# A change to a kernel

A Trainium2 kernel in Tile. Each change is traced through the code before it is run; then its result is given, and at the end why.

## The inputs

From the reference program:

~~~python
D_MODEL = 1024
BATCH = 1
SEQ = 512
DEPTH = 1
CHUNK = 64
GM_GROUPS = 8
GM_GROUP_DIM = D_MODEL // GM_GROUPS
GM_WIDTH = GM_GROUPS * GM_GROUP_DIM
GM_BLOCK = 128
DN_HEADS = 8
DN_DK = 128
DN_DV = 128
DN_KEY = DN_HEADS * DN_DK
DN_VAL = DN_HEADS * DN_DV
DN_CONV = 4
MOE_GROUPS = 4
MOE_EXPERTS_PER_GROUP = 8
N_EXPERTS = MOE_GROUPS * MOE_EXPERTS_PER_GROUP
MOE_TOPK = 2
D_EXPERT = D_MODEL // 2
MOE_BLOCK = 128
LN_EPS = 1e-5
RMS_EPS = 1e-6
L2_EPS = 1e-6
DEEPNORM_ALPHA = (2 * DEPTH) ** 0.25
DEEPNORM_BETA = (8 * DEPTH) ** -0.25
IN_SIZES = (2 * GM_WIDTH, 2 * DN_KEY + DN_VAL, DN_VAL, DN_HEADS, DN_HEADS, D_MODEL, D_MODEL)
IN_WIDTH = 2 * GM_WIDTH + 2 * DN_KEY + 2 * DN_VAL + 2 * DN_HEADS + 2 * D_MODEL
kernel_name = "hybrid_gmlp_gdn_hiermoe_deepnorm"
~~~

The reference program's inputs, by name, type and shape:

~~~text
x: float32 [1, 512, 1024]
ln_in_g: float32 [1024]
ln_in_b: float32 [1024]
w_in: float32 [1, 1024, 8208]
b_in: float32 [1, 8208]
gm_ln_g: float32 [1, 1024]
gm_ln_b: float32 [1, 1024]
gm_w_s: float32 [1, 8, 128, 128]
gm_b_s: float32 [1, 8, 128]
dn_conv_w: float32 [1, 4, 3072]
dn_a_log: float32 [1, 8]
dn_dt_bias: float32 [1, 8]
dn_norm_w: float32 [1, 128]
w_pa: float32 [1, 1024, 1024]
w_pb: float32 [1, 1024, 1024]
w_o: float32 [1, 1024, 1024]
ln1_g: float32 [1, 1024]
ln1_b: float32 [1, 1024]
w_rg: float32 [1, 1024, 4]
b_rg: float32 [1, 4]
w_re: float32 [1, 1024, 32]
b_re: float32 [1, 32]
w1: float32 [1, 32, 1024, 512]
w3: float32 [1, 32, 1024, 512]
w2: float32 [1, 32, 512, 1024]
ln2_g: float32 [1, 1024]
ln2_b: float32 [1, 1024]
~~~

## The kernel

This version passes the check below. Parts that the changes do not touch are left out, as marked.

~~~python
import math
from contextlib import ExitStack
import concourse.bass as bass
import concourse.tile as tile
from concourse import mybir
from concourse.bass import ds
F32 = mybir.dt.float32
F32R = mybir.dt.float32r
BF = mybir.dt.bfloat16
F16 = mybir.dt.float16
I32 = mybir.dt.int32
AF = mybir.ActivationFunctionType
OP = mybir.AluOpType
AX = mybir.AxisListType
ET = mybir.EngineType
PSUM = bass.MemoryType.PSUM
DRAM = bass.MemoryType.DRAM
T, D, NT, KD, H = 512, 1024, 4, 8, 8
E, FE = 32, 512
NP = 2
NB = 32 + 64 * NP
NA = 64
# ... lines 23 to 30 left out
OOB = 1e4
# ... lines 32 to 38 left out
def bc(ap, n, at):
    dims = [list(d) for d in ap.ap]
    dims.insert(at, [0, n])
    return bass.AP(tensor=ap.tensor, offset=ap.offset, ap=dims)
# ... lines 43 to 51 left out
class Rec:
    OUTS = ("out", "accum_out")
    def __init__(self, nc):
        self.nc, self.ops, self.rank, self.after, self.notes, self.psum = nc, [], 0, None, {}, set()
# ... lines 56 to 58 left out
    def add(self, attr, eng, name, args, kw):
        op = Op(eng, name, args, kw)
        op.attr, op.rank = attr, self.rank
        op.after = self.after if eng in self.after_on else None
        aps = [(k not in self.OUTS and not (i == 0 and "out" not in kw), x)
               for i, (k, x) in enumerate([(None, x) for x in args] + list(kw.items()))
# ... lines 65 to 67 left out
        self.psum.update(x.tensor.name for _, x in aps if isinstance(x, bass.AP) and x.space == PSUM)
        op.wide = False
        op.cost, op.late = self.cost(op)
# ... lines 71 to 73 left out
    def hull(x):
        if isinstance(x, Lazy) or x.space != DRAM:
# ... lines 76 to 80 left out
    def cost(self, op):
# ... lines 82 to 90 left out
        column = any(isinstance(x, bass.AP) and x.space != DRAM and x.shape[-1] == 1
# ... lines 92 to 122 left out
        if n < 16:
            d = 1010 if any(x is OP.pow for x in op.kw.values()) else 205
# ... lines 125 to 127 left out
    def order(self):
        ops = self.ops
        last = {}
        for i, op in enumerate(ops):
            op.i, op.deps, op.outs = i, set() if op.after is None else {op.after.i}, []
# ... lines 133 to 153 left out
        while len(out) < len(ops):
            best = None
            for e, w in waiting.items():
                if w:
                    t = max(free[e], min(ready[o.i] for o in w))
                    if best is None or t < best[0]:
# ... lines 160 to 169 left out
            if e == "PE":
                if op.wide != wide and wide is not None:
# ... lines 172 to 176 left out
            for j in op.outs:
                o = ops[j]
                if op.name == "dma_start" or o.eng != e:
                    lat = op.late + (0 if op.name == "dma_start" else 60)
                else:
                    lat = op.cost if e == "PE" else op.late + 30
# ... lines 183 to 196 left out
        self.ops, self.rank, self.after, self.notes = [], 0, None, {}
# ... lines 198 to 202 left out
class Lazy:
    def __init__(self, old, make):
        self.make, self.tensor, self.ap, self.offset, self.dtype, self.x = make, old.tensor, old.ap, old.offset, F32R, None
    def get(self):
        if self.x is None:
# ... lines 208 to 212 left out
    def tile(self, shape, dt, name, tag=None):
        t, n = self.tiles.setdefault(tag or name, ([], [0]))
        if len(t) < self.bufs:
            t.append(self.pool.tile(shape, dt, name=name, **({"tag": tag} if tag else {})))
        n[0] += 1
        x = t[(n[0] - 1) % self.bufs]
        if list(x.shape) == list(shape):
            return x
        dims, step = [], 1
        for d in reversed(shape[1:]):
            dims.insert(0, [step, d])
            step *= d
        return bass.AP(tensor=x.tensor, offset=x.offset, ap=[[list(x.ap[0])[0], shape[0]]] + dims)
class K:
    def __init__(self, nc, tc, a):
        self.nc, self.tc, self.a, self.pre = nc, tc, a, {}
    def consts(self, S, M, W):
# ... lines 230 to 232 left out
        def new(name, shape, dt=F32):
            keep = name in ("ident", "mhalf", "ones")
            c[name] = (S if keep else M).tile(shape, dt, name=name)
            return c[name]
        def iota(pool, name, shape, pat, base, cm):
            t = pool.tile(shape, F32, name=name)
            g.iota(t, pattern=pat, base=base, channel_multiplier=cm, allow_small_or_imprecise_dtypes=True)
            return t
        nc.scalar.dma_start(out=new("cols", [128, NCOLS]), in_=a["cols"])
        d = iota(W, "iota_d", [128, 128], [[1, 128]], 0, -1)
        v.tensor_scalar(new("ident", [128, 128]), d, 0.0, None, op0=OP.is_equal)
        v.memset(new("mhalf", [128, 8]), -0.5)
        yield
        nc.after, nc.after_on = self.norms[1], ("ACT",)
# ... lines 247 to 253 left out
        g.iota(p, pattern=[[0, 1]], base=0, channel_multiplier=1)
        j = W.tile([128, 128], I32, name="iota_j")
        g.iota(j, pattern=[[1, 128]], base=0, channel_multiplier=0)
# ... lines 257 to 267 left out
        v.tensor_scalar(new("blk8", [128, 128]), jf, pf, None, op0=OP.is_equal)
# ... lines 269 to 272 left out
        i8 = iota(W, "i8", [128, 8], [[1, 8]], 0, 0)
        v.tensor_scalar(new("del8", [128, 8]), i8, q7, None, op0=OP.is_equal)
        for b, m in ((3, 32), (4, 32), (5, 64)):
            pb, pf, jf = fields(b, m)
            if b == 3:
                v.tensor_scalar(new("blk8c", [128, 32]), jf[:, 0:32], pf, None, op0=OP.is_equal)
# ... lines 279 to 282 left out
            v.tensor_scalar(new("lev%d" % b, [128, m]), jf[:, 0:m], pf, od, op0=OP.is_equal, op1=OP.mult)
        for name, b, n, m in (("in32", 5, 4, 128), ("in64", 6, 2, 128), ("half", 5, 2, 64)):
            _, pf, _ = fields(b, m)
            v.tensor_scalar(new(name, [128, n]), i8[:, 0:n], pf, None, op0=OP.is_equal)
        def iota(name, shape, pat, base, cm):
            t = S.tile(shape, F32, name=name)
            g.iota(t, pattern=pat, base=base, channel_multiplier=cm, allow_small_or_imprecise_dtypes=True)
# ... lines 290 to 292 left out
        iota("iota", [128, NB], [[1, NB]], 0, 0)
        iota("rev", [128, 4], [[-1, 4]], 4, 0)
        iota("seq", [128, E], [[1, 4], [4, 8]], 0, 0)
        q = c["seq"].rearrange("p (g j) -> p g j", g=4)
        v.tensor_scalar(c["seq"], c["seq"], 8.0 + 1.0 / 64, None, op0=OP.mult)
        v.tensor_scalar(q[:, 0:NPRE, 0:1], q[:, 0:NPRE, 0:1], -1e4, 1e3, op0=OP.add, op1=OP.mult)
        iota("apart", [128, E], [[385, 4], [96, 8]], 1288, 0)
# ... lines 300 to 306 left out
        iota("tok", [128, 2 * NT], [[1, 2], [256, NT]], -4 * T, 2)
# ... lines 308 to 310 left out
    def ln_stats(self, P, x, nm):
        nc, v = self.nc, self.nc.vector
        st = P.tile([128, 2, 6], F32, name="st" + nm)
        for i in range(2):
            v.bn_stats(out=st[:, i], in_=x[:, i * 512:(i + 1) * 512])
        return self.ln_finish(P, st, nm)
    def ln_finish(self, P, st, nm):
        nc, v = self.nc, self.nc.vector
        mv = P.tile([128, 2], F32, name="mv" + nm)
        v.bn_aggr(out=mv, in_=st)
        ve = P.tile([128, 1], F32, name="ve" + nm)
        v.tensor_scalar(ve, mv[:, 1:2], LN_EPS, None, op0=OP.add)
        rs = P.tile([128, 1], F32, name="rs" + nm)
        nc.gpsimd.tensor_tensor(out=rs, in0=ve, in1=self.c["mhalf"][:, 0:1], op=OP.pow)
        nm_ = P.tile([128, 1], F32, name="nm" + nm)
        v.scalar_tensor_tensor(out=nm_, in0=mv[:, 0:1], scalar=-1.0, in1=rs, op0=OP.mult, op1=OP.mult)
        return rs, nm_
    def chunk(self, src, shape, to=None, ahead=100):
# ... lines 329 to 336 left out
    def column(self, idx):
        return self.chunk(self.a["wt"][idx], [128, KD, 128])
    def load_big(self, src, cond=None):
        raw = self.raws[self.nraw % len(self.raws)]
        self.nraw += 1
        kw = {} if cond is None else {"cond": cond}
        self.loaded = self.nc.sync.dma_start(out=raw, in_=src, **kw)
        return raw
    def add_raws(self, pool, n):
        for i in range(n):
            self.raws.append(pool.tile([128, 2048], F32, name="raw%d" % len(self.raws)))
    def split(self, hi, lo, src):
        return self.nc.scalar.copy(out=hi, in_=src), self.nc.vector.tensor_sub(out=lo, in0=src, in1=hi)
    def mm3(self, ps, ks, group=1, first=True, final=True):
        n, last = 0 if first else 1, 3 * len(ks) - (1 if first else 0)
        last = last if final else -1
        for g in range(0, len(ks), group):
            kg = ks[g:g + group]
            for x, y in [p for (lh, ll), (rh, rl) in kg for p in ((lh, rh), (ll, rh))] + \
                        [(lh, rl) for (lh, ll), (rh, rl) in kg]:
                self.nc.tensor.matmul(ps, x, y, start=n == 0, stop=n == last)
                n += 1
    def proj(self, idx, act=None):
        if act is None:
            act = [(self.hTh[:, k], self.hTl[:, k]) for k in range(KD)]
        hi, lo = self.pre.pop(idx) if idx in self.pre else self.column(idx)
        ps = self.pd.tile([128, T], F32, name="pd", tag="pd")
        self.nc.rank += 1
        self.mm3(ps, [((hi[:, k], lo[:, k]), act[k]) for k in range(KD)])
        self.nc.rank -= 1
        return ps
    def tr4(self, ps, src):
        for j in range(4):
            self.nc.tensor.transpose(ps[:, j], src[:, j], self.c["ident"])
    def norm_in(self, xs, W, P):
        nc, a, c = self.nc, self.a, self.c
        self.norms = []
        for t, x in enumerate(xs):
            nc.sync.dma_start(out=x, in_=a["x"][t * 128:(t + 1) * 128, :])
        for t, x in enumerate(xs):
            nc.rank = 2 * t - (1 if t == 1 else 0)
            self.st_in.append(self.ln_stats(self.keep, x, "i%d" % t))
        for t, x in enumerate(xs):
            rs, nm = self.st_in[t]
            nc.rank = 2 * t
            for q in range(2):
                sl = slice(q * 512, (q + 1) * 512)
                self.norms.append(nc.scalar.activation(out=x[:, sl], in_=x[:, sl], func=AF.Identity, bias=nm, scale=rs))
                ps = P[t % 2].tile([128, 4, 128], F32, name="psi", tag=("g2", "pd")[t % 2])
                self.tr4(ps, x[:, sl].rearrange("p (j n) -> p j n", j=4))
                f = W.tile([128, 4, 128], F32, name="f")
                for j in range(4):
                    k = q * 4 + j
                    g, b = (c["cols"][:, i + k:i + k + 1] for i in (C_LNG, C_LNB))
                    if q:
                        nc.vector.tensor_scalar(f[:, j], ps[:, j], g, b, op0=OP.mult, op1=OP.add)
                    else:
                        nc.scalar.activation(out=f[:, j], in_=ps[:, j], func=AF.Identity, bias=b, scale=g)
                sl = (slice(None), slice(q * 4, q * 4 + 4), slice(t * 128, (t + 1) * 128))
                self.split(self.hTh[sl], self.hTl[sl], f)
    def decay(self, W, P, S):
# ... lines 398 to 400 left out
        ps = self.pd.tile([128, T], F32, name="pd", tag="pd")
        nc.rank += 1
        for k in range(0, KD, 4):
            for y in (self.hTh, self.hTl):
                for j in range(4):
                    nc.tensor.matmul(ps[32 * j:32 * j + 32], raw[:, k + j, 0:32], y[:, k + j].bitcast(F32),
                                     start=k == 0 and y is self.hTh, stop=k == 4 and y is self.hTl)
# ... lines 408 to 411 left out
        v.tensor_scalar(ab, ps, c["cols"][:, C_AB:C_AB + 1], None, op0=OP.add)
        pt = P.tile([128, NT, 16], F32, name="pt", tag="g2")
# ... lines 414 to 453 left out
        pg = P.tile([128, 2, NT * H], F32, name="pg", tag="g2")
# ... lines 455 to 468 left out
        gt = P.tile([NT * H, 128], F32, name="pgt", tag="g2")
# ... lines 470 to 488 left out
    def gmlp(self, S, W, P, PV, between):
# ... lines 490 to 501 left out
        nc.after = None
# ... lines 503 to 505 left out
        for n in range(2):
            pss = [PV.tile([128, 512], F32, name="pv%d" % t, tag="pv%d" % t) for t in range(NT)]
            for kc in range(4):
                hi, lo = self.chunk(a["wv"][n, kc], [128, 2, 512], part[kc] if n == 0 else part[kc - 2] if kc > 1 else None,
                                    nc.rank - 2 * kc - 1)
                for k2 in range(2):
                    k = kc * 2 + k2
                    for t in range(NT):
                        tk = slice(t * 128, (t + 1) * 128)
                        for i, (x, y) in enumerate(((self.hTh, hi), (self.hTh, lo), (self.hTl, hi))):
# ... lines 516 to 527 left out
        for g in range(8):
# ... lines 529 to 531 left out
            ps = P.tile([128, NT, 128], F32, name="psp", tag="g2")
            for t in range(NT):
                nc.tensor.matmul(ps[:, t], vt[t][:, g * 128:(g + 1) * 128], ws[:, g], start=True, stop=True)
            y = W.tile([128, NT, 128], F32, name="ya")
            v.tensor_tensor(out=y, in0=ps, in1=bc(rows[R_BS][:, g * 128:(g + 1) * 128], NT, 1), op=OP.add)
# ... lines 537 to 539 left out
        raw = self.wraw.tile([128, KD, 128], F32, name="raw")
        nc.sync.dma_start(out=raw, in_=a["wt"][0])
        self.pre = {0: raw, 9: self.column(9), 10: self.column(10)}
        nc.after = gelu
        between()
        for i in range(8):
# ... lines 546 to 548 left out
            pa = self.proj(10 + 2 * i, [(yh[:, k], yl[:, k]) for k in range(KD)])
            v.scalar_tensor_tensor(out=self.m1[i], in0=tg, scalar=1.0, in1=pa, op0=OP.add, op1=OP.mult)
    def conv(self, W, ps, tileno, bcol, out):
        nc, c = self.nc, self.c
        col = lambda i: c["cols"][:, i:i + 1]
        xp = self.xp[self.nxp % 2]
        self.nxp += 1
        nc.scalar.activation(out=xp[:, 3:515], in_=ps, func=AF.Identity, bias=col(bcol))
        cw = C_CONV + 4 * tileno
        acc = W.tile([128, T], F32, name="acc")
        nc.scalar.activation(out=acc, in_=xp[:, 3:515], func=AF.Copy, scale=col(cw + 3))
        for j in (2, 1, 0):
            nc.vector.scalar_tensor_tensor(out=acc, in0=xp[:, j:j + 512], scalar=col(cw + j), in1=acc,
# ... lines 562 to 657 left out
    def chain(self, s, W, W1, PF, PW, PS):
# ... lines 659 to 726 left out
        for j in range(4):
            if j:
# ... lines 729 to 731 left out
                R = W.tile([128, 128], F32, name="R")
# ... lines 733 to 736 left out
            else:
                R = vb[:, 0]
# ... lines 739 to 802 left out
    def residual(self, S, W):
        nc, a = self.nc, self.a
        for t in range(NT):
            x = self.h1s[t]
# ... lines 807 to 809 left out
        for row, op in ((R_LIG, OP.mult), (R_LIB, OP.add)):
# ... lines 811 to 813 left out
            for t in range(NT):
                nc.vector.tensor_tensor(out=self.h1s[t], in0=self.h1s[t], in1=g, op=op)
    def router_weights(self, S, W, P):
        nc, c, a = self.nc, self.c, self.a
        self.wr = wr = S.tile([128, KD, 36], F32, name="wr")
        self.lc = lc = self.keep.tile([128, 2, KD], F32, name="lc")
        nc.scalar.dma_start(out=wr, in_=a["wr"])
        nc.scalar.dma_start(out=lc, in_=a["l1c"])
        wb = W.tile([128, KD, 36], F32, name="wb")
        nc.gpsimd.tensor_tensor(out=wb, in0=wr, in1=bc(lc[:, 1], 36, 2), op=OP.mult)
        nc.gpsimd.tensor_tensor(out=wr, in0=wr, in1=bc(lc[:, 0], 36, 2), op=OP.mult)
        pw = P.tile([128, 72], F32, name="pw")
        ws = W.tile([128, 2, 36], F32, name="ws")
        for i, w in enumerate((wr, wb)):
# ... lines 828 to 832 left out
    def out_ln1(self, S, W, PO, PT, lg, h1_dram, router):
# ... lines 834 to 836 left out
        for n in range(2):
            wo.append([])
            for kc in range(2):
                raw = self.load_big(a["wo"][n, kc])
                with self.tc.high_priority(offset=(self.tc.cur_priority - self.p_merge) * (n == 0)):
                    if n == kc == 0:
                        x = [self.first[:, i] for i in range(2)]
# ... lines 844 to 861 left out
        def half(t, n):
            r, sl, ps = self.h1s[t], slice(n * 512, (n + 1) * 512), banks[t, n]
            if n == 0:
                sts[t] = W.tile([128, 2, 6], F32, name="st1%d" % (t % 2))
            with self.tc.high_priority():
                v.scalar_tensor_tensor(out=r[:, sl], in0=ps, scalar=0.5, in1=r[:, sl], op0=OP.mult, op1=OP.add)
                v.bn_stats(out=sts[t][:, n], in_=r[:, sl])
                ps = PT.tile([128, 4, 128], F32, name="ph", tag="ph%d" % n)
                self.tr4(ps, r[:, sl].rearrange("p (j n) -> p j n", j=4))
                x = W.tile([128, 4, 128], F32, name="rT%d%d" % (n, t % 2))
                act.copy(out=x, in_=ps)
# ... lines 873 to 878 left out
        for t in range(NT):
            tk = slice(t * 128, (t + 1) * 128)
            r = self.h1s[t]
            for n in range(1 if t < 2 else 0, 2):
                product(t, n, [0, 1])
                half(t, n)
            rT, st = rTs[t], sts[t]
            with self.tc.high_priority():
                for k in range(KD):
                    nc.tensor.matmul(lps[:, t], rT[k // 4][:, k % 4], self.wr[:, k, :], start=k == 0, stop=k == KD - 1)
                rs, nm = self.ln_finish(W, st, "1")
                bt = W.tile([128, 36], F32, name="bt")
                v.scalar_tensor_tensor(out=bt, in0=self.sw[:, 0], scalar=nm, in1=self.sw[:, 1], op0=OP.mult, op1=OP.add)
                v.scalar_tensor_tensor(out=lg[:, t], in0=lps[:, t], scalar=rs, in1=bt, op0=OP.mult, op1=OP.add)
                router.tile(t)
                if t == 1:
                    router.order()
                    router.place(0)
                if t:
                    router.place(t)
# ... lines 899 to 904 stand in the diff
        free = [self.raws[(self.nraw + i) % n] for i in range(n)]
        half = [x[:, i * D:(i + 1) * D] for x in free[:8] for i in range(2)]
        self.h1f, (g, b, self.l2g, self.l2b), self.ys = half[0:4], half[4:8], half[8:16]
        self.raws, self.nraw = free[8:], 0
        for i, y in enumerate(self.ys):
            sl = slice(i * 128, (i + 1) * 128)
            x = nc.sync.dma_start(out=y, in_=y_dram[sl, :])
            if i == 0:
                self.behind(x, stores)
            nc.sync.dma_start(out=yo[sl, :], in_=y)
        for t in range(NT):
            nc.sync.dma_start(out=self.h1f[t], in_=h1_dram[t * 128:(t + 1) * 128, :])
        for x, row in ((g, R_L1G), (b, R_L1B), (self.l2g, R_L2G), (self.l2b, R_L2B)):
            nc.sync.dma_start(out=x, in_=row_bc(a["rows"], row))
        for x in (g, b):
            nc.scalar.activation(out=x, in_=x, func=AF.Copy, scale=ALPHA)
        for x in self.h1f:
            nc.vector.tensor_tensor(out=x, in0=x, in1=g, op=OP.mult)
# ... lines 923 to 928 left out
            for k in range(2):
                y = self.ys[2 * t + k]
                nc.sync.dma_start(out=y, in_=yo.rearrange("(t p k) n -> t k p n", p=128, k=2)[t, k])
                v.scalar_tensor_tensor(out=f, in0=y, scalar=r.g[:, t, k:k + 1], in1=f, op0=OP.mult, op1=OP.add)
            rs, nm = self.ln_stats(W, f, "2")
            act.activation(out=f, in_=f, func=AF.Identity, bias=nm, scale=rs)
            v.tensor_tensor(out=f, in0=f, in1=self.l2g, op=OP.mult)
            v.tensor_tensor(out=f, in0=f, in1=self.l2b, op=OP.add)
            self.behind(nc.sync.dma_start(out=a["out"][t * 128:(t + 1) * 128, :], in_=f), self.stores)
    def behind(self, x, others):
        for y in others:
            self.tc.add_manual_dep(x.ins, y.ins.name, mybir.DependencyInfo(
                mybir.DependencyClass.Sync, mybir.DependencyReason.DATA), reason="rows of the output")
class Router:
    def __init__(self, nc, tc, S, W, P, cst, lg, persist):
        self.nc, self.tc, self.S, self.W, self.P, self.cst, self.lg, self.persist = nc, tc, S, W, P, cst, lg, persist
        self.gm = S.tile([128, NT, 1], F32, name="gm")
        self.v8 = S.tile([128, NT, 8], F32, name="v8")
# ... lines 947 to 956 stand in the diff
        nc, W, cst = self.nc, self.W, self.cst
        v = nc.vector
        gl = self.lg[:, t, 0:4]
        gm = self.gm[:, t]
        v.tensor_reduce(out=gm, in_=gl, axis=AX.X, op=OP.max)
        sc = W.tile([128, 4], F32, name="sc")
        v.scalar_tensor_tensor(out=sc, in0=gl, scalar=gm, in1=cst["rev"], op0=OP.is_ge, op1=OP.mult)
        mx = W.tile([128, 1], F32, name="mx")
        v.tensor_reduce(out=mx, in_=sc, axis=AX.X, op=OP.max)
        ng = W.tile([128, 4], F32, name="ng")
        v.tensor_scalar(ng, sc, mx, -1e30, op0=OP.not_equal, op1=OP.mult)
        lm = W.tile([128, E], F32, name="lm")
        v.tensor_tensor(out=lm.rearrange("p (g e) -> p g e", g=4), in0=bc(ng, 8, 2),
                        in1=self.lg[:, t, 4:36].rearrange("p (g e) -> p g e", g=4), op=OP.add)
        v8 = self.v8[:, t]
        v.max(out=v8, in_=lm)
        e8 = W.tile([128, 8], mybir.dt.uint32, name="e8")
        v.max_index(out=e8, in_max=v8, in_values=lm)
        ef = self.ek[:, :, t]
        v.tensor_copy(out=ef, in_=e8[:, 0:2])
    def order(self):
        nc, W, cst, v, g = self.nc, self.W, self.cst, self.nc.vector, self.nc.gpsimd
        for t in range(2):
            q = W.tile([128, 2, E], BF, name="oq")
            v.tensor_tensor(out=q, in0=bc(cst["iota"][:, 0:E], 2, 1), in1=bc(self.ek[:, :, t], E, 2), op=OP.is_equal)
            for k in range(2):
                nc.tensor.matmul(self.cps[:, NT], cst["ones_bf"], q[:, k], start=t + k == 0, stop=t + k == 2)
        gj = lambda x: x.rearrange("p (g j) -> p g j", g=4)
        f = W.tile([128, E], F32, name="of_")
        v.tensor_scalar(f, self.cps[:, NT], 0.0, None, op0=OP.is_gt)
        v.memset(gj(f)[:, 0:NPRE, 0:1], 1.0)
        sc = W.tile([128, E], F32, name="os_")
        v.scalar_tensor_tensor(out=sc, in0=self.cps[:, NT], scalar=64.0, in1=cst["apart"], op0=OP.mult, op1=OP.add)
# ... lines 990 to 996 left out
        v.tensor_tensor(out=gj(lt), in0=gj(sc), in1=bc(mn, 8, 2), op=OP.is_equal)
        v.scalar_tensor_tensor(out=lt, in0=sc, scalar=1e6, in1=lt, op0=OP.is_lt, op1=OP.mult)
        v.tensor_tensor(out=f, in0=f, in1=cst["seq"], op=OP.mult)
        v.tensor_tensor(out=f, in0=f, in1=cst["apart"], op=OP.add)
        v.tensor_tensor(out=f, in0=f, in1=self.cps[:, NT], op=OP.subtract)
        v.scalar_tensor_tensor(out=f, in0=lt, scalar=4096.0, in1=f, op0=OP.mult, op1=OP.add)
        eq = W.tile([128, E, E], BF, name="oeq")
        v.tensor_tensor(out=eq, in0=bc(f, E, 1), in1=bc(f, E, 2), op=OP.is_lt)
        pos = W.tile([128, E], F32, name="op_")
        v.tensor_reduce(out=pos, in_=eq, axis=AX.X, op=OP.add)
        v.tensor_tensor(out=eq, in0=bc(pos, E, 1), in1=bc(cst["iota"][:, 0:E], E, 2), op=OP.is_equal)
        g.tensor_tensor(out=eq, in0=eq, in1=bc(cst["iota"][:, 0:E], E, 1), op=OP.mult)
        v.tensor_reduce(out=self.ord, in_=eq, axis=AX.X, op=OP.add)
        v.tensor_copy(out=self.ordi, in_=self.ord)
    def place(self, t):
        nc, W, cst, v = self.nc, self.W, self.cst, self.nc.vector
        mk = self.mk[:, :, t]
        v.tensor_tensor(out=mk, in0=bc(self.ord, 2, 1), in1=bc(self.ek[:, :, t], E, 2), op=OP.is_equal)
        v.tensor_tensor(out=self.M[:, t], in0=mk[:, 0], in1=mk[:, 1], op=OP.add)
# ... lines 1016 to 1021 stand in the diff
        v.tensor_tensor(out=tmp, in0=mk, in1=bc(self.cps[:, t], 2, 1), op=OP.mult)
        rk = self.rk[:, :, t]
        v.tensor_reduce(out=rk, in_=tmp, axis=AX.X, op=OP.add)
        oh = W.tile([128, 2, NB], F16, name="oh")
        v.tensor_tensor(out=oh, in0=bc(cst["iota"], 2, 1), in1=bc(rk, NB, 2), op=OP.is_equal)
# ... lines 1027 to 1033 stand in the diff
            v.tensor_scalar(self.idx2[0:n, i], self.sps[i][0:n], 4.0 * T, None, op0=OP.add)
            v.tensor_scalar(self.idx[0:n, i], self.idx2[0:n, i], 1, None, op0=OP.arith_shift_right)
        for t in range(NT):
            nc.tensor.matmul(self.cps[:, NT], self.cst["ones_bf"], self.M[:, t], start=t == 0, stop=t == NT - 1)
        nc.scalar.copy(out=self.cnt, in_=self.cps[:, NT])
    def rest(self, R):
        nc, cst, persist, cnt = self.nc, self.cst, self.persist, self.cnt
        v = nc.vector
        self.cnti = persist.tile([128, 3, E], I32, name="cnti")
        self.g = g = persist.tile([128, NT, 2], F32, name="g")
        self.nov = persist.tile([128, 1], I32, name="nov")
        self.oi = persist.tile([128, 4, 7], I32, name="oi")
        self.of = persist.tile([128, 3, 7], F32, name="of")
        self.islot = persist.tile([128, NP, E], I32, name="islot")
        self.itail = persist.tile([32, E], I32, name="itail")
        self.lidx, self.lidx2, self.lother = (persist.tile([128, 1], I32, name=n) for n in ("lidx", "lidx2", "lother"))
        self.lgate = persist.tile([128, 2], F32, name="lgate")
        self.flag = persist.tile([128, 1], I32, name="flag")
        yield
# ... lines 1053 to 1104 left out
        v.tensor_tensor(out=ge4, in0=bc(gr, 4, 1), in1=bc(gr, 4, 2), op=OP.is_equal)
# ... lines 1106 to 1114 left out
        for b in range(NX):
            v.tensor_scalar(fl[:, b], cnt, float(NB) * (b + 1), None, op0=OP.is_gt)
# ... lines 1117 to 1119 left out
        v.tensor_tensor_scan(inc, cst["onesx"], flf, 0.0, OP.mult, OP.add)
# ... lines 1121 to 1125 left out
        v.tensor_tensor(out=ov, in0=bc(inc, 7, 1), in1=bc(cst["iota"][:, 1:8], NX * E, 2), op=OP.is_equal)
# ... lines 1127 to 1130 left out
        for b in range(NX):
            v.tensor_scalar(stb[:, 0, b], cnt, -float(NB) * (b + 1), None, op0=OP.add)
            v.tensor_scalar(stb[:, 1, b], cnt, 0.0, float(NB) * (b + 1), op0=OP.mult, op1=OP.add)
# ... lines 1134 to 1137 left out
        for j, src in enumerate((ei.rearrange("p b e -> p (b e)"), stb[:, 0].rearrange("p b e -> p (b e)"),
# ... lines 1139 to 1146 left out
    def rows(self, W, idx2, n, slot, tail):
        v, w = self.nc.vector, n.shape[1]
        x = W.tile([128, 2, w], F32, name="rx%d" % w)
        v.tensor_copy(out=x[0:NA, 0], in_=idx2[0:NA, 0])
        v.tensor_copy(out=x[0:NB - NA, 1], in_=idx2[0:NB - NA, 1])
# ... lines 1152 to 1165 left out
    def units(self, W, n, out):
# ... lines 1167 to 1171 left out
        v.tensor_scalar(a[:, 0], n, float(NB), None, op0=OP.min)
        v.tensor_tensor(out=a[:, 1], in0=a[:, 0], in1=a[:, 2], op=OP.subtract)
        v.tensor_copy(out=out, in_=a)
    def overflow(self, W, ps, i):
# ... lines 1176 to 1179 left out
        v.tensor_scalar(r, self.ek, of[:, 0], 1e4, op0=OP.not_equal, op1=OP.mult)
        v.scalar_tensor_tensor(out=r, in0=self.rk, scalar=of[:, 2], in1=r, op0=OP.subtract, op1=OP.add)
        idx, idx2 = (W.tile([128, 2, 1], I32, name=n) for n in ("ofx", "ofx2"))
        for h, (a, b) in enumerate(((0, NA), (NA, NB))):
            for k in range(2):
                for t in range(NT):
                    oh = W.tile([128, 128], F16, name="ofo")
                    v.tensor_scalar(oh[:, 0:b - a], self.cst["iota"][:, a:b], r[:, k, t:t + 1], None, op0=OP.is_equal)
                    nc.tensor.matmul(ps[h][0:b - a, 0:1], oh[:, 0:b - a], self.cst["tok16"][:, k, t:t + 1],
                                     start=k == 0 and t == 0, stop=k == 1 and t == NT - 1)
            v.tensor_scalar(idx2[0:b - a, h], ps[h][0:b - a, 0:1], 4.0 * T, None, op0=OP.add)
            v.tensor_scalar(idx[0:b - a, h], idx2[0:b - a, h], 1, None, op0=OP.arith_shift_right)
        slot = W.tile([128, NP, 1], I32, name="ofs")
        tail = W.tile([32, 1], I32, name="oft")
        self.rows(W, idx2, of[:, 1], slot, tail)
        return idx, slot, tail
class Experts:
    def __init__(self, kk, ctx, cst, land, h1_dram, y_dram):
        nc, tc = kk.nc, kk.tc
        self.nc, self.tc, self.cst, self.land, self.h1_dram, self.y_dram, self.kk = nc, tc, cst, land, h1_dram, y_dram, kk
        self.stores, self.behind, self.tracked = [], None, False
# ... lines 1201 to 1207 stand in the diff
        xt = self.ec(self.tile_pool(name="ext", bufs=1))
        self.x = [xt.tile([128, KD, NB], F32, name="x%d" % i) for i in range(2)]
        self.xs = [xt.tile([128, KD, 32], F32, name="xs%d" % i) for i in range(2)]
        self.hp = self.ec(self.tile_pool(name="ehp", bufs=1))
        self.yp = self.ec(self.tile_pool(name="eyp", bufs=1))
        self.nland = [0, 0]
    def clear(self):
        for t in [self.u[:, NP, 0:256]] + [self.u[:, p] for p in range(NP)] + [self.y0[:, 0:256]] + self.y:
            n = t.shape[1] // 128
            self.nc.scalar.activation(out=t.rearrange("p (a n) -> p a n", a=n), in_=bc(self.cst["ident"], n, 1),
                                      func=AF.Copy, scale=0.0)
    def run(self, blocks, more=None, clear=None, tail=None):
        nc, kk, nb = self.nc, self.kk, len(blocks)
        steps = []
        for b in range(nb + 1):
            steps += [(b, c) for c in range(4)] if b < nb else []
            steps += [(b - 1, 4), (b - 1, 5)] if b else []
        conds, self.raw, todo = {}, {}, iter(steps)
        def load(n, always=False):
            for _, (b, c) in zip(range(n), todo):
                blk = blocks[b]
                if blk[5] and not always and b not in conds:
                    m = nc.values_load(blk[4][0], engines=(ET.SP,), min_val=0, max_val=NB,
                                       skip_runtime_bounds_check_because="counts of tokens")
                    conds[b] = m > 0
                self.raw[b, c] = kk.load_big(blk[1]()[c], conds.get(b))
# ... lines 1234 to 1256 stand in the diff
            if b + 3 < nb:
                self.fetch(b + 3, 0)
            if tail and b >= RT:
                tail(b, 0)
            if b < nb:
                self.parts(b, self.up)
                if tail and b == RT:
                    n = kk.nraw % len(kk.raws)
                    kk.raws = kk.raws[n:] + kk.raws[:n]
                    self.spare, kk.raws, kk.nraw = kk.raws[0:4], kk.raws[4:], 0
                else:
                    load(4)
                self.gate(b)
            if b + 1 < nb:
                self.turn_x(b + 1)
            if b + 2 < nb:
                self.fetch(b + 2, 1)
            next(more, None)
            if b:
                self.parts(b - 1, self.down)
                load(2)
            next(more, None)
            if b < nb:
                self.turn(b)
            if b and not (tail and b == nb):
# ... lines 1282 to 1285 left out
    def n(self, b, e=ET.PE, i=0):
        s = self.s[b]
        if ("n", e, i) not in s:
            lo, hi = ((0, NB), (-64, 32), (0, 128))[i]
            s["n", e, i] = self.nc.values_load(self.blocks[b][4][i], engines=(e,), min_val=lo, max_val=hi,
                                               skip_runtime_bounds_check_because="counts of tokens")
        return s["n", e, i]
    def parts(self, b, f):
        n, d = self.n(b), self.n(b, ET.PE, 1)
        with self.tc.If(d > 0):
            f(b, None)
        with ExitStack() as st:
            for p in range(NP):
                st.enter_context(self.tc.If(n > 32 + 64 * p))
                f(b, p)
    def fetch(self, b, i):
        n = (NA, NB - NA)[i]
        x = self.land[i][self.nland[i] % len(self.land[i])][0:n]
        with ExitStack() as st:
            if i:
                st.enter_context(self.tc.If(self.n(b, ET.Pool) > NA))
            self.nc.gpsimd.indirect_dma_start(out=x, out_offset=None, in_=self.h1_dram,
                                              in_offset=bass.IndirectOffsetOnAxis(ap=self.blocks[b][2 + i], axis=0),
# ... lines 1309 to 1315 stand in the diff
        k5 = 512 // m
        def affine(x, rows, parts):
            n = rows.stop - rows.start
            for src, k0, k1 in parts:
# ... lines 1320 to 1330 stand in the diff
                for k in range(k0, k1):
                    nc.tensor.transpose(z[:, (k - k0) * m:(k - k0 + 1) * m], r[1][:, k * 128:k * 128 + 128], ident[0:m, 0:m])
        with self.tc.If(self.n(b, ET.DVE) > NA):
            affine(x, slice(NA, NB), zs)
            v.tensor_copy(out=xs, in_=x[:, :, ds(self.n(b, ET.DVE, 2), 32)])
        affine(x, slice(0, NA), ((self.t[0], 0, KD),))
    def place(self, p):
        return (4, 0, 32) if p is None else (2, 64 * p, 64)
    def up(self, b, p):
        x, (n, r0, r) = self.xs[b % 2] if p is None else self.s[b]["x"], self.place(p)
        c = 1024 // n
        for k in range(KD):
            for q in range(n):
                o = k % 2 * 1024 + q * c
                self.nc.tensor.matmul(self.u[q * r:(q + 1) * r, NP if p is None else p, 0:c], x[:, k, r0:r0 + r],
                                      self.raw[b, k // 2][:, o:o + c], start=k == 0, stop=k == KD - 1)
    def gate(self, b):
        n = 2 * NP + 1
        u = self.u.rearrange("p a n -> p (a n)")[:, 0:256 * n].rearrange("p (a w n) -> p a w n", a=n, w=2)
# ... lines 1350 to 1352 left out
    def turn(self, b):
        h, n = self.s[b]["h"], 2 * NP
        self.s[b]["t"] = x = self.hp.tile([128, n + 1, 128], F32, name="hT")
        self.nc.tensor.transpose(self.t[1][:, 0:128], h[:, n], self.cst["ident"])
        for i in range(n):
            self.nc.tensor.transpose(self.t[0][:, i * 128:i * 128 + 128], h[:, i], self.cst["ident"])
        self.nc.scalar.copy(out=x[:, n], in_=self.t[1][:, 0:128])
        self.nc.scalar.copy(out=x[:, 0:n].rearrange("p i n -> p (i n)"), in_=self.t[0])
    def down(self, b, p):
        t, (n, _, r) = self.s[b]["t"], self.place(p)
        c = 1024 // n
        y = self.y0 if p is None else self.y[p]
        for k in range(4):
            i, j = (2 * NP, k) if p is None else (2 * p + k % 2, k // 2)
# ... lines 1367 to 1370 left out
    def late(self, i):
        return self.Y[32 * i:32 * i + 32].rearrange("r (q n) -> r q n", q=4)
    def scatter(self, out, idx, src):
# ... lines 1374 to 1378 left out
        if out.tensor.name == self.y_dram.tensor.name and not self.tracked:
# ... lines 1380 to 1382 left out
    def store_y(self, b, tail=None):
        nc, (itail, islot) = self.nc, self.blocks[b][0]
        i = b - (E - NL)
        late = tail and i >= 0
        small = self.late(i) if late else self.yp.tile([32, 4, 256], F32, name="ysmall")
        for q in range(4):
            src = self.y0[q * 32:(q + 1) * 32, 0:256]
            if late:
# ... lines 1391 to 1393 left out
        if late:
# ... lines 1395 to 1398 left out
        self.scatter(self.y_dram, itail, small.rearrange("r q n -> r (q n)"))
        for p in range(NP):
            self.scatter(self.y_dram.rearrange("r (q n) -> (r q) n", q=2), islot[:, p], large[:, p])
class Tail:
    def __init__(self, kk, ex, r, W, h1_dram, y_dram, O):
        self.kk, self.ex, self.r, self.W, self.h1_dram, self.y_dram, self.O = kk, ex, r, W, h1_dram, y_dram, O
        self.nc, kk.stores, self.f = kk.nc, [], kk.h1s
    def __call__(self, b, at):
        nc, kk, ex, r = self.nc, self.kk, self.ex, self.r
        v, g, act, m = nc.vector, nc.gpsimd, nc.scalar, 128 - 32
        if (b, at) == (RT, 1):
            (self.g, self.b), (self.F, ex.Y) = ([x[:, i * D:(i + 1) * D] for i in range(2)] for x in ex.spare[0:2])
            self.y = ex.spare[2:4]
# ... lines 1412 to 1416 left out
            self.gather(self.F, self.h1_dram, r.lidx, T)
# ... lines 1418 to 1425 left out
        elif (b, at) == (RT + 4, 0):
            kk.behind(self.load(0), ex.stores)
            self.load(1)
        elif (b, at) == (RT + 4, 1):
            self.add(0, 1)
            self.load(2)
            self.load(3)
            self.gather(self.O, self.y_dram, r.lother, 2 * T)
        elif (b, at) == (RT + 5, 0):
            self.apply((0, 1), self.stats(0, 1))
        elif (b, at) == (RT + 5, 1):
            self.add(2, 3)
            v.scalar_tensor_tensor(out=self.F, in0=self.O, scalar=r.lgate[:, 1:2], in1=self.F, op0=OP.mult, op1=OP.add)
        elif (b, at) == (RT + 6, 0):
            self.m = self.stats(2, 3)
        elif (b, at) == (RT + 6, 1):
            self.apply((2, 3), self.m)
            for t in range(NT):
                kk.stores.append(nc.sync.dma_start(out=kk.a["out"][t * 128:(t + 1) * 128, :], in_=self.f[t]))
                if t == 0:
                    kk.behind(kk.stores[0], [ex.last])
            v.scalar_tensor_tensor(out=self.F[0:m], in0=ex.Y[0:m], scalar=r.lgate[0:m, 0:1], in1=self.F[0:m],
                                   op0=OP.mult, op1=OP.add)
        elif (b, at) == (E, 2):
            F = self.F
            for q in range(4):
                f = F[m:128, q * 256:(q + 1) * 256]
                v.scalar_tensor_tensor(out=f, in0=ex.y0[q * 32:(q + 1) * 32, 0:256], scalar=r.lgate[m:128, 0:1], in1=f,
# ... lines 1454 to 1459 left out
    def gather(self, out, src, idx, n):
        x = self.nc.gpsimd.indirect_dma_start(out=out, out_offset=None, in_=src, in_offset=bass.IndirectOffsetOnAxis(ap=idx, axis=0),
                                              bounds_check=n - 1, oob_is_err=False)
        if src is self.y_dram:
            self.kk.behind(x, self.ex.stores)
    def spread(self, rows, scale):
        nc, ex = self.nc, self.ex
        for x, row in zip((self.g, self.b), rows):
            for i, t in enumerate(ex.t):
# ... lines 1469 to 1475 left out
    def load(self, t):
        return self.nc.scalar.dma_start(out=self.y[t % 2], in_=self.y_dram[t * 256:(t + 1) * 256, :].rearrange(
            "(p k) n -> p (k n)", k=2))
# ... lines 1479 to 1483 left out
    def stats(self, *xs):
        nc, v, n, st, mv, ve, rs = self.nc, self.nc.vector, len(xs), [], [], [], []
        for j, x in enumerate(xs):
            x = self.f[x] if isinstance(x, int) else x
            st.append(self.W.tile([128, 2, 6], F32, name="te%d" % j))
            for i in range(2):
                v.bn_stats(out=st[j][:, i], in_=x[:, i * 512:(i + 1) * 512])
        for j in range(n):
            mv.append(self.W.tile([128, 2], F32, name="tm%d" % j))
            v.bn_aggr(out=mv[j], in_=st[j])
# ... lines 1494 to 1507 left out
def build(nc, tc, a):
    kk = K(nc, tc, a)
    opened = []
    def pool(name, bufs=1, side="left", space=None):
        kw = dict(name=name, bufs=bufs, side=side)
        if space is not None:
            kw["space"] = space
        if space is not DRAM:
            kw["reuse_waits"] = "tile"
        p = tc.tile_pool(**kw)
        t = p.__enter__()
        opened.append((p, t))
        return t
    def close(*ts):
        for t in ts:
            i = [j for j, (p, x) in enumerate(opened) if x is t][0]
            opened.pop(i)[0].__exit__(None, None, None)
    DR = pool("dram", space=DRAM)
    h1_dram = DR.tile([T, D], F32, name="h1_dram")
    kk.g_dram = DR.tile([H * NT, 128], F32, name="g_dram")
    y_dram = nc.dram_tensor("y_rows", (2 * T, D), F32, kind="Internal").ap()
# ... lines 1529 to 1532 left out
    kk.keep, kk.st_in = C, []
    HT = pool("hT")
    kk.hTh = HT.tile([128, KD, T], F32R, name="hTh", tag="hTh")
    kk.hTl = HT.tile([128, KD, T], F32R, name="hTl", tag="hTl")
    M1 = pool("m1")
    kk.m1 = [M1.tile([128, T], F32, name="m1_%d" % i) for i in range(8)]
    CM = pool("mconsts")
    WR, WH, WL = pool("wraw", 3), pool("whi", 2), pool("wlo", 2)
    kk.wraw, kk.whi, kk.wlo = Static(WR, 3), Static(WH, 2), Static(WL, 2)
    kk.DC = DC = pool("decay")
    kk.yb = []
    PD = pool("pd", 2, space=PSUM)
    kk.pd = Static(PD, 2)
    GP, GV = pool("gp", 2, space=PSUM), pool("gv", space=PSUM)
# ... lines 1547 to 1549 left out
    kk.nc = rec = Rec(nc)
    gp, gv, gw = Static(GP, 2), Static(GV), Static(GW, 2)
    kk.vt = [GS.tile([128, D], F32, name="vt%d" % t) for t in range(NT)]
    kk.ya = [GS.tile([128, KD, T], F32R, name=n) for n in ("yah", "yal")]
# ... lines 1554 to 1560 left out
    kk.hb = CM.tile([128, 16], F32, name="hb")
# ... lines 1562 to 1564 left out
    rec.after = None
    kk.pre = {i: kk.column(i) for i in (27, 26)}
# ... lines 1567 to 1569 left out
    kk.xp, kk.nxp = [HX.tile([128, T + 3], F32, name="xp%d" % i) for i in range(2)], 0
    for x in kk.xp:
# ... lines 1572 to 1575 left out
    PF, PW, PS = pool("pf", 1, space=PSUM), pool("pw", 2, space=PSUM), pool("ps", 1, space=PSUM)
    front, chain = (Static(HW, 2), Static(HW1), Static(PF)), (Static(PW, 2), Static(PS))
    kk.tgs = []
    st = kk.front(0, *front)
    rec.rank = 2.5
    kk.gates_b(TG, range(0, 2))
    for h in range(H):
# ... lines 1583 to 1585 left out
        first = len(rec.ops)
        kk.chain(st, *front, *chain)
        zeros.append(rec.sync.dma_start(out=y_dram[h * 128:(h + 1) * 128, :].rearrange("p (a n) -> p a n", a=4),
                                        in_=bc(zero, 4, 1)))
        st = nxt
    rec.rank, rec.after, rec.after_on = 2 * H, rec.ops[first], ("PE", "ACT", "SP")
    kk.gates_b(TG, range(2, 8))
    kk.pre = {i: kk.column(i) for i in (65, 66)}
# ... lines 1594 to 1598 left out
    kk.mh = MH.tile([128, KD, T], F32R, name="mh")
    MR = pool("mr", side="right")
    RH = pool("h1s", side="right")
    kk.h1s = [RH.tile([128, D], F32, name="h1s%d" % t) for t in range(NT)]
    MM = pool("mm", side="right")
    kk.ml = MM.tile([128, KD, T], F32R, name="ml")
    MW = pool("mw", 2, side="right")
    LI = pool("li", side="right")
    PR = pool("pr", space=PSUM)
    kk.merge(Static(MW, 2))
    rec.rank = 2
    kk.residual(Static(LI), LI)
    kk.router_weights(MM, LI, PR)
    rec.emit(tc)
    kk.nc = nc
    close(PR, LI, MW, PD, TG, DC, WL, WH, WR, CM, M1)
    ER = pool("ew")
    kk.first = HT.tile([128, 2, 2048], F32R, name="first", tag="hTh")
    low = HT.tile([128, 2, 2048], F32, name="rawl", tag="hTl")
    kk.raws, kk.nraw = [low[:, i] for i in range(2)], 0
# ... lines 1619 to 1624 stand in the diff
    r.gd_dram = gd_dram
    kk.out_ln1(OS, OS, OP_, OT, lg, h1_dram, r)
    with tc.high_priority():
        r.sort()
    close(OT, OP_, RP, OS, MM, OH)
    ER2 = pool("ew2")
    early, kk.raws, kk.nraw = kk.raws, [], 0
    kk.add_raws(ER, 6)
    high = HT.tile([128, 2, 2048], F32, name="rawh", tag="hTh")
    kk.raws += early[1:] + early[:1] + [high[:, i] for i in range(2)]
    kk.add_raws(ER2, 6)
# ... lines 1636 to 1642 stand in the diff
    next(rest)
    def chunks(w13, w2):
        return [w13[i] for i in range(4)] + [w2[i] for i in range(2)]
    def static(e):
        return lambda: chunks(a["w13"][e], a["w2"][e])
    def dynamic(at):
        ids = []
        def srcs():
            if not ids:
                ev = nc.values_load(at, engines=(ET.SP,), min_val=0, max_val=E - 1,
                                    skip_runtime_bounds_check_because="ids of experts")
                ids.append(chunks(*(a[w][ds(ev, 1)].rearrange("a c p n -> (a c) p n") for w in ("w13", "w2"))))
            return ids[0]
        return srcs
    blocks = [((r.itail[:, e:e + 1], r.islot[:, :, e:e + 1]), static(e % 4 * 8 + e // 4) if e < NPRE else dynamic(r.ordi[0:1, e:e + 1]),
               r.idx[0:NA, 0, e:e + 1], r.idx[0:NB - NA, 1, e:e + 1], [r.cnti[0:1, i, e:e + 1] for i in range(3)], e >= NPRE)
              for e in range(E)]
    tail = Tail(kk, ex, r, RS, h1_dram, y_dram, land[3])
    with tc.manual_schedule():
        ex.run(blocks, rest, ex.clear, tail)
        for _ in rest:
            pass
    flag = nc.values_load(r.flag[0:1, 0:1], min_val=0, max_val=64, skip_runtime_bounds_check_because="sums of counts")
    with tc.If(flag > 0):
        kk.finish_rows(h1_dram, y_dram, yo_dram, ex.stores)
        ex.y_dram, ex.tracked = yo_dram, True
        ex.run(blocks[E - NL:])
        nv = nc.values_load(r.nov[0:1, 0:1], min_val=0, max_val=5,
                            skip_runtime_bounds_check_because="counts of blocks")
        with tc.For_i(0, nv, 1) as i:
            so = C.tile([128, 4, 1], I32, name="so")
            nc.vector.tensor_copy(out=so, in_=r.oi[:, :, ds(i, 1)])
            idx, slot, last = r.overflow(C, ex.t, i)
            ex.run([((last, slot), dynamic(so[0:1, 0, 0:1]), idx[0:NA, 0], idx[0:NB - NA, 1],
# ... lines 1677 to 1682 left out
    exs.close()
# ... lines 1684 to 1686 left out
def _pack(x, ln_in_g, ln_in_b, w_in, b_in, gm_ln_g, gm_ln_b, gm_w_s, gm_b_s, dn_conv_w, dn_a_log,
# ... lines 1688 to 1691 left out
    def tiles(m, cols, start=0):
        m = m[:, start:start + cols]
        n = cols // 128
        return m.reshape(KD, 128, n, 128).transpose(2, 1, 0, 3).reshape(n, 128, 1024)
# ... lines 1696 to 1716 left out
    return {
# ... lines 1718 to 1720 left out
        "wr": np.concatenate([w_rg[0], w_re[0]], 1).reshape(KD, 128, 36).transpose(1, 0, 2),
# ... lines 1722 to 1739 left out
~~~

## The check

Each version is built for the chip and then run in the instruction-level simulator with its race detector on. The run must end, and the outputs must be finite and agree with the reference within bounds. A version can fail by a data race, a semaphore race, a deadlock, NaN or inf, wrong values, a read of memory that it has not written, or a refusal by the build. The simulator fills memory that was never written with NaN and refuses most reads of bytes that still belong to an earlier tile. Tile gives a tile its slot at its first write; tiles of one tag take their slots in the order in which the code first writes them, while other ready work may be reordered; a deadlock over slots is found when the kernel is built. The race detector takes semaphore waits and drains, with what follows from them, as order. Queue order serves between TensorE's matmuls and transposes, except in the row-tile case below; on another engine it does not order a compute instruction's write after an earlier compute instruction's read, whatever the distance. It also counts as data races, when nothing orders them, two engines on one PSUM bank and 32-partition quadrant, reads included; two matmuls from different row tiles of one tiling mode into one bank and quadrant; and two Pool instructions in which different Q7 cores both read or both write the same 16 partitions, the cores being counted from each operand's start partition. A wait on an engine's compute instruction covers its earlier compute instructions. Most reads of SBUF or PSUM bytes last written under another tensor's name are refused, padding included.

## Change 1, to the kernel above

~~~diff
--- before.py
+++ after.py
@@ -899,6 +899,15 @@
             for sl in (slice(0, 512), slice(512, 1024)):
                 act.activation(out=r[:, sl], in_=r[:, sl], func=AF.Identity, bias=nm, scale=rs)
                 nc.scalar.dma_start(out=h1_dram[tk, sl], in_=r[:, sl])
+            if t:
+                first = [0, 1] if t == 1 else [t]
+                with ExitStack() as st:
+                    if t == NT - 1:
+                        st.enter_context(self.tc.high_priority())
+                    for s in first:
+                        for k in range(KD):
+                            nc.tensor.matmul(self.t0[:, k * NA:(k + 1) * NA], self.h1s[s][:, k * 128:(k + 1) * 128],
+                                             router.O[:, s], start=s + k == 0, stop=s == NT - 1 and k == KD - 1)
     def finish_rows(self, h1_dram, y_dram, yo, stores):
         nc, a = self.nc, self.a
         n = len(self.raws)
@@ -947,10 +956,13 @@
         self.mk = S.tile([128, 2, NT, E], F32, name="mk")
         self.M = S.tile([128, NT, E], BF, name="M")
         self.cps = P.tile([128, NT + 1, E], F32, name="cps")
-        self.sps = [P.tile([128, E], F32, name="sps%d" % i) for i in range(2)]
+        sps = P.tile([128, 2, E], F32, name="sps")
+        self.sps = [sps[:, i] for i in range(2)]
         self.rk, self.ek = (persist.tile([128, 2, NT], F32, name=n) for n in ("rk", "ek"))
         self.idx, self.idx2 = (persist.tile([128, 2, E], I32, name=n) for n in ("idx", "idx2"))
         self.cnt = S.tile([128, E], F32, name="cnt")
+        self.O = W.tile([128, NT, NA], F32, name="O")
+        self.far = W.tile([128, 1], F32, name="far")
         self.ord = persist.tile([128, E], F32, name="ord")
         self.ordi = persist.tile([128, E], I32, name="ordi")
     def tile(self, t):
@@ -1016,6 +1028,9 @@
         for s in range(t + 1):
             nc.tensor.matmul(self.cps[:, t], cst["ustrict"] if s == t else cst["ones_bf"], self.M[:, s],
                              start=s == 0, stop=s == t)
+        v.tensor_scalar(self.far, self.M[:, t, 0:1], -1e4, 1e4, op0=OP.mult, op1=OP.add)
+        v.scalar_tensor_tensor(out=self.O[:, t], in0=bc(self.cps[:, t, 0], NA, 1), scalar=self.far, in1=cst["iota"][:, 0:NA],
+                               op0=OP.add, op1=OP.is_equal)
         wt = W.tile([128, 2, E], F16, name="wt")
         v.tensor_tensor(out=wt, in0=mk, in1=bc(cst["tok"][:, :, t], E, 2), op=OP.mult)
         tmp = W.tile([128, 2, E], F32, name="tmp")
@@ -1027,7 +1042,7 @@
         for i, (a, b) in enumerate(((0, NA), (NA, NB))):
             for k in range(2):
                 nc.tensor.matmul(self.sps[i][0:b - a], oh[:, k, a:b], wt[:, k],
-                                 start=k == 0 and t == 0, stop=k == 1 and t == NT - 1)
+                                 start=i + k + t == 0, stop=i + k == 2 and t == NT - 1)
     def sort(self):
         nc, v = self.nc, self.nc.vector
         for i, n in enumerate((NA, NB - NA)):
@@ -1201,7 +1216,7 @@
         self.ec = ctx.enter_context
         self.tile_pool = lambda **kw: tc.tile_pool(reuse_waits="tile", **kw)
         ps = self.ec(self.tile_pool(name="eps", bufs=1, space=PSUM))
-        self.t = [ps.tile([128, 512], F32, name="t%d" % i) for i in range(2)]
+        self.t = [kk.t0, ps.tile([128, 512], F32, name="t1")]
         self.y = [ps.tile([128, 512], F32, name="y%d" % i) for i in range(NP)]
         self.y0 = ps.tile([128, 512], F32, name="yz")
         self.u = ps.tile([128, NP + 1, 512], F32, name="u")
@@ -1234,23 +1249,19 @@
                 self.last = kk.loaded
         more = more or iter(())
         self.blocks, self.s = blocks, [{} for _ in blocks]
-        late = 3 if clear else 0
-        load(len(kk.raws) - late, True)
+        load(len(kk.raws), True)
         if clear:
             for x in self.x:
                 nc.gpsimd.memset(x[:, :, NA:96], 0.0)
-        for b in range(min(3, nb)):
+            self.s[0]["r"] = [None]
+        for b in range(1 if clear else 0, min(3, nb)):
             self.fetch(b, 0)
         if clear:
             clear()
         next(more, None)
         self.fetch(0, 1)
         next(more, None)
-        def rest():
-            for i in range(late):
-                nc.vector.memset(kk.raws[(kk.nraw + i) % len(kk.raws)][:, 0:1], 0.0)
-            load(late, True)
-        self.turn_x(0, rest)
+        self.turn_x(0)
         if nb > 1:
             self.fetch(1, 1)
         for b in range(nb + 1):
@@ -1309,7 +1320,7 @@
                                               bounds_check=T - 1, oob_is_err=False)
         self.s[b].setdefault("r", []).append(x)
         self.nland[i] += 1
-    def turn_x(self, b, then=None):
+    def turn_x(self, b):
         nc, v, r, lc, m, ident = self.nc, self.nc.vector, self.s[b]["r"], self.kk.lc, NB - NA, self.cst["ident"]
         x = self.s[b]["x"] = self.x[b % 2]
         xs = self.xs[b % 2]
@@ -1320,11 +1331,9 @@
                 v.tensor_tensor(out=x[:, k0:k1, rows], in0=src.rearrange("p (k n) -> p k n", k=k1 - k0)[:, :, 0:n],
                                 in1=bc(lc[:, 0, k0:k1], n, 2), op=OP.mult)
             v.tensor_tensor(out=x[:, :, rows], in0=x[:, :, rows], in1=bc(lc[:, 1], n, 2), op=OP.add)
-        for k in range(KD):
+        for k in range(KD if r[0] is not None else 0):
             nc.tensor.transpose(self.t[0][:, k * NA:k * NA + NA], r[0][:, k * 128:k * 128 + 128], ident[0:NA, 0:NA])
         affine(xs, slice(0, 32), ((self.t[0], 0, KD),))
-        if then:
-            then()
         zs = [(self.t[1][:, 0:k5 * m], 0, k5), (self.y[NP - 1][:, 0:(KD - k5) * m], k5, KD)]
         with self.tc.If(self.n(b) > NA):
             for z, k0, k1 in zs:
@@ -1619,6 +1628,8 @@
     kk.add_raws(MR, 1)
     kk.oh = OH = pool("oh")
     OS = pool("os", side="right")
+    XP = pool("xp", space=PSUM)
+    kk.t0 = XP.tile([128, 512], F32, name="t0")
     RP = pool("rp", space=PSUM)
     OP_, OT = pool("po", 2, space=PSUM), pool("pt", 1, space=PSUM)
     r = Router(nc, tc, RS, OS, RP, c, lg, RS)
@@ -1636,7 +1647,7 @@
     land = kk.mh.rearrange("p k n -> p (k n)").bitcast(F32)
     land = [land[:, i * D:(i + 1) * D] for i in range(4)]
     exs = ExitStack()
-    ex = Experts(kk, exs, c, ((land[0], land[1], land[3]), land[2:3]), h1_dram, y_dram)
+    ex = Experts(kk, exs, c, ((land[0], land[3], land[1]), land[2:3]), h1_dram, y_dram)
     ex.behind = zeros
     RR = pool("rr", side="right")
     rest = r.rest(RR)
~~~

### Trace

1. Hunks in order.
- `out_ln1`: new fp32 matmuls `h1s[s]^T @ router.O[:, s]` into the new PSUM tile `t0`, one `start` for the whole bank.
- `Router.__init__`: two `sps` tiles become one `[128, 2, E]` tile. New SBUF tiles `O [128,4,64]` and `far [128,1]` in pool `os`.
- `place`: two VectorE instructions write `far` and `O[:, t]`, reading `M` and `cps`.
- `place`: `sps` flags become `start=i + k + t == 0`, `stop=i + k == 2 and t == NT - 1`.
- `Experts.__init__`: `t[0]` is `kk.t0`.
- `run`: `late` and `rest()` go, all raws load at once, and `fetch(0, 0)` is skipped under `clear`, with `r = [None]`.
- `turn_x`: `then` goes, and transposes are skipped when `r[0] is None`.
- `build`: new PSUM pool `xp` before `rp`.
- `build`: `land[0]` ring becomes `(land0, land3, land1)`.

2. PSUM space. During `out_ln1` before the change: `cps` 1, `sps0` and `sps1` 2, `pt` tags `ph0` and `ph1` 2, pool `po` with 2 bufs, and `lps`. The lines that allocate `lps` and the `po` tiles are left out. After it: `t0` adds 1 and the merged `sps` (64 fp32 columns, 256 B) removes 1, so the count is unchanged. Expert phase: `t0` 1, `t1` 1, `y` 2, `yz` 1, `u` 3, which is 8 banks, as before. `XP` is opened before `RP` and is missing from `close(OT, OP_, RP, OS, MM, OH)`, so it sits under the pools that close and stays alive. Its closing at the end is in lines left out.

3. Shared `sps` bank. NA = 64, NB = 160. `sps[0]` is partitions 0:64, columns 0:32. `sps[1]` is partitions 0:96, columns 32:64. The Trainium skill, "PSUM — Partial Sum Buffer", says a `first_mm` matmul clears the written-bits of the whole bank only on the quadrants it writes, and that a matmul without it adds where the bit is set and overwrites where it is clear.
- t=0, i=0, k=0: start, M=64, clears quadrants 0 and 1.
- t=0, i=0, k=1: adds.
- t=0, i=1, k=0: no start, M=96. Quadrants 0 and 1, columns 32:64, are clear and get overwritten. Quadrant 2 (partitions 64:96) was never cleared in this group.
Before the change this matmul had `start=k == 0 and t == 0` and cleared quadrants 0 to 2 of its own bank.

4. What are quadrant 2's bits in that bank? Earlier phases hold all eight banks: `pd` 2, `gp` 2, `gv` with four `pv` tags, later `pf`, `pw`, `ps`. `proj`, the `pv` products and `psp` write 128 partitions by 512 columns, so each leaves bits set on columns 32:64 of quadrant 2. No printed line memsets `sps`. If the bits are set, the first i=1 matmul adds onto bytes that the tile `sps` never wrote: an earlier tile's partial sum, or NaN. Which bank `sps` receives, and its last writer, cannot be formed from the printed lines. A clear bit needs a last user that started there and left columns 32:64 unwritten, as the narrow `pw [128, 72]` does not: it covers them.

5. Where does the stale sum go? Partitions 64:96 of `sps[1]` are ranks 128 to 159. `sort` runs `v.tensor_scalar(self.idx2[0:n, i], self.sps[i][0:n], 4.0 * T, ...)` with n = 96 and converts to int32. An empty slot should give 0 + 2048, and so `idx` = 1024, beyond `bounds_check=T - 1`. With a stale addend s it gives 2048 + s. Small activations keep `idx` near 1024 and out of bounds. With 1024 assignments over 32 experts the mean count is 32, so ranks from 128 up are probably empty, and `fetch(b, 1)` runs only under `n > NA`. `rows` copies `idx2[0:NB - NA, 1]` and takes the count `n`, and its masking lines are left out. The outputs might survive finite stale values. The accumulation itself still consumes bytes of an earlier tile, and the VectorE read in `sort` takes the result. This is the fault.

6. `stop` on `sps`. Only t=3, i=1, k=1 carries it, and `sps[0]` has none of its own. On the chip the last flag has no observable effect. Both reads in `sort` follow the final matmul, and a shared bank is serialised by Tile.

7. The `t0` group. Every matmul has stationary `h1s[s][:, k*128:(k+1)*128]`, so M=128 and all four quadrants are written.
- t=1: s=0, k=0 starts and clears the whole bank. k=1..7 overwrite columns 64:512 on clear bits. s=1 adds.
- t=2: s=2 adds.
- t=3: s=3 adds, stop at k=7 (columns 448:512).
Matmuls between these go to other tiles, and two live tiles never share a bank. The single start is sound here because it covers every quadrant used.

8. `O` and `far`. `place(0)` and `place(1)` run at t=1 before the new block, `place(2)` and `place(3)` at their own t, so `O[:, s]` is written before each read. `M[:, t, 0]` is 1 where the token chose the expert at position 0, giving `far` 0, otherwise 1e4. `bc(cps[:, t, 0], 64, 1)` is one PSUM input with a step-0 dimension; `iota` and the pointer scalar are SBUF from partition 0. `O[token, r]` is 1 where the rank equals r < 64. `far` is rewritten each tile, with Tile's write-after-read wait. The last readers of `O` precede `close(OS)`.

9. Values in `t0`. `h1s[s]` is normalised in place by `act.activation` before the matmul in program order, `h1s[0]` at t=0. It is the data stored to `h1_dram`, so `t0[:, k*64 + r]` equals the old gather and transpose, with zeros in empty ranks. Block 0 uses `static(0)`; `order` forces positions for the `NPRE` experts through `seq`, consistent with `idx[:, :, 0]`. `affine` reads all 512 columns, all written.

10. Landing ring. Fetches under `clear`: block 1 to land0, block 2 to land3, block 3 (at b=0) to land1, block 4 to land0 after `turn_x(1)` at b=0. Block b uses slot (b−1) mod 3, so block 31 uses land0, block 30 land1, block 29 land3. Previously land3 held blocks 2, 5, …, 29, the same set, so the tail's `O = land[3]` is unaffected. All three are first gathered before `turn_x(0)`, as before. Later `run` calls have no `clear` and fetch block 0 normally.

11. Removed `rest()`. The memsets only delayed three loads behind VectorE. `load(len(kk.raws), True)` fills 17 distinct raws once, in the same order, and their earlier readers are tracked by tile. No data wait is lost.

12. Weighing. Steps 2 and 6 to 11 close. The open fault is the first i=1 matmul of `place(0)`, which reaches quadrant 2 of the `sps` bank without a start that cleared it. It depends on the bank's history, which makes set bits likely, and it comes before any expert work. Since the simulator follows the written-bits and refuses bytes of an earlier tile, the forecast is a refused read of stale PSUM at that accumulation or in `sort`. Wrong or non-finite indices rank second, and a pass remains possible if the bits are clear.

Verdict before the run: it reads memory that it has not written, or goes out of bounds (chance of passing: 30 in 100).

### Result

The version read memory that it had not written, or went out of bounds.

~~~text
RuntimeError: Attempt to read data for psum tensor sps_4784 (id: 18) accessed memory that's potentially conflicting with
  - pw_4458 (line 825, 
~~~

## Trying a fix

Steps 3 to 5 found it. `sps_4784` is the merged tile, and `pw_4458` (line 825, `pw [128, 72]`, where the message is cut) is the bank's earlier owner, covering columns 32:64 of partitions 64:96. The opening start must cover 96 partitions; `t0`, with 128, needs nothing.

~~~diff
--- before.py
+++ after.py
@@ -1040,8 +1040,8 @@
         oh = W.tile([128, 2, NB], F16, name="oh")
         v.tensor_tensor(out=oh, in0=bc(cst["iota"], 2, 1), in1=bc(rk, NB, 2), op=OP.is_equal)
-        for i, (a, b) in enumerate(((0, NA), (NA, NB))):
+        for i, (a, b) in list(enumerate(((0, NA), (NA, NB))))[::1 if t else -1]:
             for k in range(2):
                 nc.tensor.matmul(self.sps[i][0:b - a], oh[:, k, a:b], wt[:, k],
-                                 start=i + k + t == 0, stop=i + k == 2 and t == NT - 1)
+                                 start=i == 1 and k + t == 0, stop=i + k == 2 and t == NT - 1)
     def sort(self):
         nc, v = self.nc, self.nc.vector
~~~

At t=0 the 96-partition half now comes first, so its start clears quadrants 0 to 2 of the bank. The 64-partition half then overwrites columns 0:32 on clear bits. At t=3 the old order returns, so the stop is still on 96 partitions and last. Each half keeps its order of addition, and the bank count is unchanged. A fault in the expert phase, not reached before, remains the risk; the build itself succeeded, so a pass is likely. Chance of passing: 80 in 100.

The patched version passed the check.

The run confirms that opening the shared bank with the 96-partition half removes the refused read; the rest of the change passed with it, no hunk being tested alone, and the patched version was not run on a chip. The patch cures the fault: the stale bytes are now overwritten. It gives up nothing of the change, since the merged bank and the single start both stay. No other printed place needs mending.

## Why change 1 failed

The rule comes from the Trainium skill, "PSUM — Partial Sum Buffer": a starting matmul clears written-bits only on the quadrants it writes, and a matmul without start adds where the bit is set. Before the change, `start=k == 0 and t == 0` on a separate tile protected `sps[1]`.

By that page, a chip would also add stale data, wherever the bits of quadrant 2 are set, into the indices of ranks 128 to 159, with no error. Whether that reaches the output depends on expert counts and on left-out masking lines (not run).

The trace in hindsight. Step 3 decided it: quadrant 2 is never cleared.

Step 4 is false for `psp`: "each leaves bits set on columns 32:64". Each of its four matmuls has `start=True`, so only the last one's columns, 384:512, stay set. For the same reason step 4 is false in "A clear bit needs a last user that started there and left columns 32:64 unwritten": `psp` writes those columns, and its later starts clear their bits.

Step 10 is false in "All three are first gathered before `turn_x(0)`". Only land0 and land3 are; land1 first takes block 3 inside the loop, after `turn_x(0)`.

The result answers step 4's doubt about the bank's earlier owner as far as the message is printed: it names `pw` before it is cut. Its "it covers them" rested on left-out matmuls. Step 2's bank count, step 5's masking and step 9's `NPRE` also rested on left-out lines. The trace named no second fault, and the patched version showed none.

To carry over. When accumulation groups are merged into one PSUM bank under a single start, check that the starting matmul is issued first and writes every 32-partition quadrant that any later group writes, and that groups sharing a quadrant use disjoint columns.
